# A change to a kernel

A Trainium2 kernel in raw Bass. Each change is traced through the code before it is run; then its result is given, and at the end why.

## The inputs

From the reference program:

~~~python
D_MODEL = 1024
BATCH = 1
SEQ = 1024
DEPTH = 1
DEC_BATCH = 8
DEC_SEQ = 8
PAST_LEN = 1024
PAGE_SIZE = 128
D_MIX = D_MODEL
HEAD_DIM = 64
H_GLA = (3 * D_MIX) // (8 * HEAD_DIM)
GLA_DK = HEAD_DIM // 2
GLA_DV = HEAD_DIM
GLA_LR = 16
GLA_GATE_NORM = 16.0
GLA_CHUNK = 64
GLA_W = H_GLA * GLA_DV
POOL_WIDTH = D_MIX // 4
POOL_WINDOWS = (2, 4, 8, 16)
POOL_GROUP = POOL_WIDTH // 4
POOL_HIST = 16 - 1
H_FOX = (3 * D_MIX) // (8 * HEAD_DIM)
FOX_W = H_FOX * HEAD_DIM
Q_BLOCK = 128
N_META = 16
EPS = 1e-6
SPLIT_SIZES = (H_GLA * GLA_DK, H_GLA * GLA_DK, GLA_W, GLA_LR, GLA_W,
               POOL_WIDTH, POOL_WIDTH,
               FOX_W, FOX_W, FOX_W, H_FOX, FOX_W)
D_IN = sum(SPLIT_SIZES)
SPLIT_IDX = tuple(sum(SPLIT_SIZES[:i + 1]) for i in range(len(SPLIT_SIZES) - 1))
kernel_name = "hymba_gla_pool_fox_step"
_drawn_inputs = setup_inputs
def setup_inputs(seed: int = 0) -> dict:
    key = jax.random.key(seed)
    ks = jax.random.split(key, 24)
    n_pages = PAST_LEN // PAGE_SIZE
    n_used = DEC_BATCH * n_pages
    n_phys = (n_used * 5) // 4
    nrm = jax.random.normal
    page_table = jax.random.permutation(ks[0], n_phys)[:n_used].reshape(DEC_BATCH, n_pages).astype(jnp.int32)
    fox_bias_base = jnp.linspace(1.0, 4.0, H_FOX)[None, :]
    return {
        "x_prompt": nrm(ks[1], (BATCH, SEQ, D_MODEL), jnp.float32),
        "x_sample": nrm(ks[2], (DEC_BATCH, DEC_SEQ, D_MODEL), jnp.float32),
        "cache_fox_k": nrm(ks[3], (DEPTH, n_phys, PAGE_SIZE, H_FOX, HEAD_DIM), jnp.float32),
        "cache_fox_v": nrm(ks[4], (DEPTH, n_phys, PAGE_SIZE, H_FOX, HEAD_DIM), jnp.float32),
        "cache_fox_logf": jax.nn.log_sigmoid(2.0 + 0.5 * nrm(ks[5], (DEPTH, n_phys, PAGE_SIZE, H_FOX), jnp.float32)),
        "state_gla": 0.5 * nrm(ks[6], (DEPTH, DEC_BATCH, H_GLA, GLA_DK, GLA_DV), jnp.float32),
        "state_pool": nrm(ks[7], (DEPTH, DEC_BATCH, POOL_HIST, POOL_WIDTH), jnp.float32),
        "page_table": page_table,
        "meta_tokens": nrm(ks[8], (N_META, D_MODEL), jnp.float32),
        "norm_pre": 1.0 + 0.05 * nrm(ks[9], (DEPTH, D_MODEL), jnp.float32),
        "norm_post": 1.0 + 0.05 * nrm(ks[10], (DEPTH, D_MODEL), jnp.float32),
        "w_in": nrm(ks[11], (DEPTH, D_MODEL, D_IN), jnp.float32) * D_MODEL ** -0.5,
        "gla_w_up": nrm(ks[12], (DEPTH, GLA_LR, H_GLA * GLA_DK), jnp.float32) * GLA_LR ** -0.5,
        "gla_b_gate": 0.1 * nrm(ks[13], (DEPTH, H_GLA * GLA_DK), jnp.float32),
        "gla_norm": 1.0 + 0.05 * nrm(ks[14], (DEPTH, GLA_DV), jnp.float32),
        "pool_w": nrm(ks[15], (DEPTH, 4, POOL_GROUP, POOL_GROUP), jnp.float32) * POOL_GROUP ** -0.5,
        "pool_scale": 1.0 + 0.1 * nrm(ks[16], (DEPTH, POOL_WIDTH), jnp.float32),
        "fox_b_f": fox_bias_base + 0.3 * nrm(ks[17], (DEPTH, H_FOX), jnp.float32),
        "w_out": nrm(ks[18], (DEPTH, D_MIX, D_MODEL), jnp.float32) * D_MIX ** -0.5,
    }
def setup_inputs(seed=0):
    import zlib
    import numpy as np
    out = dict(_drawn_inputs(seed))
    spreads = {}
    factors = {'cache_fox_logf': 3.956}
    for name, (base, spread) in spreads.items():
        noise = np.random.default_rng([zlib.crc32(name.encode()), seed]).standard_normal(out[name].shape)
        drawn = base * np.exp(spread * noise) if base else spread * noise
        out[name] = __import__('jax').numpy.asarray(drawn.astype(out[name].dtype))
    for name, factor in factors.items():
        out[name] = (out[name] * factor).astype(out[name].dtype)
    return out
~~~

## The kernel

This version passes the check below. Parts that the changes do not touch are left out, as marked.

~~~python
from contextlib import ExitStack
import concourse.bass as bass
from concourse import mybir
F32 = mybir.dt.float32
F32R = mybir.dt.float32r
BF16 = mybir.dt.bfloat16
I32 = mybir.dt.int32
ALU = mybir.AluOpType
ACT = mybir.ActivationFunctionType
AX = mybir.AxisListType
P = 128
D = 1024
KT = D // P
SEQ, NMETA = 1024, 16
NB, TS = 8, 8
LP = NMETA + SEQ
NS = NB * TS
NT = LP + NS
TH = NT // 3
NTILE = SEQ // P
# ... lines 21 to 23 left out
PAGE, NPAGE = 128, 8
PAST = PAGE * NPAGE
HIST = 15
CH = 64
# ... lines 28 to 46 left out
C_FK, C_FV, C_GG, C_PG, C_FG = 9, 14, 17, 20, 22
# ... lines 48 to 50 left out
GBLOCKS = [(NMETA + P * j, P) for j in range(NTILE)] + [(LP, NS), (0, NMETA)]
PIECES = [(NMETA, SLOT), (NMETA + SLOT, SLOT), (NMETA + 2 * SLOT, NT - NMETA - 2 * SLOT)]
def side_jobs():
# ... lines 54 to 61 left out
    for j in range(NTILE):
        if j:
            gla += [("out", j - 1)]
        gla += [("scores", j), ("state", 2 * j + 1), ("state", 2 * j + 2)]
    gla += [("sample_scores",), ("out", 7), ("sample_out",), ("sample_state", 0), ("sample_state", 1)]
    for c in range(4):
        s[9 + c] = gla[len(gla) * c // 4:len(gla) * (c + 1) // 4]
    s[13] = [("meansq", i, q) for i in range(3) for q in range(3)]
    s[14] = [("k_rows", t) for t in range(9)]
    s[16] = [("fv_rows", t) for t in range(9)]
    return s
STEPS = {1: (1, 10), 4: (2, 24), 5: (17, 24), 6: (14, 24), 8: (12, 24), 13: (8, 20), 14: (12, 24), 16: (6, 24)}
SIDE = side_jobs()
def p1_chunks(j):
    m = NMETA + P * (j + 1)
    n = -(-m // 512)
    edges = [(m * i // n + 15) // 16 * 16 for i in range(n)] + [m]
    return list(zip(edges[:-1], edges[1:]))
HALF = 512
P1_UNITS = [(j, c) for j in range(NTILE) for c in range(len(p1_chunks(j)))]
P2_UNITS = [(half, b) for half in range(2) for b in range(5 if half == 0 else 9)]
SAMPLE_THIRDS = [(0, 344), (344, 688), (688, 1024)]
def p2_shape(half, b):
    lo = NMETA + HALF * half
# ... lines 86 to 104 stand in the diff
        c0, c1 = p1_chunks(j)[c]
        return (c1 - c0) / 600 + 0.1
    for j, c in P1_UNITS:
        steps.append(([("S", ("P1", 0, j, c))], p1_cost(j, c), 0.0))
# ... lines 109 to 151 stand in the diff
        behind_samples += given == len(samples)
        if behind_samples > WO_BEHIND and k < KT:
            order.append(("W", k))
            if k:
                order.append(("X", k - 1))
            k += 1
        elif k == KT and n == len(steps) - 5:
            order.append(("X", KT - 1))
            order.append(("Y", ("proj", PROJ[0])))
        elif n == len(steps) - 2:
            order.append(("Y", ("proj", PROJ[1])))
    assert given == len(samples) and k == KT
    order.append(("V", behind))
    for n, t in enumerate(PROJ):
        if n >= 2:
            order.append(("Y", ("proj", t)))
        if n:
            order.append(("E", ("proj", PROJ[n - 1])))
        order.append(("S", ("proj", t)))
        if n == 0:
            order.append(("R", ("sum", 2, 1)))
    return order + [("E", ("proj", PROJ[-1]))]
# ... lines 174 to 176 left out
RING = [k for c in range(NCHUNK) for k in SIDE[c]] + [k for t, k in PLAN if t == "R"]
RI = {k: i for i, k in enumerate(RING)}
NSIDE = sum(len(SIDE[c]) for c in range(NCHUNK))
SUSERS = [k for t, k in PLAN if t == "S"]
SF = {k: i for i, k in enumerate(SUSERS)}
def slot_of(user):
    return SF[user] % 2
P1S = [k for k in SUSERS if k[0] == "P1"]
P2S = [k[1:] for k in SUSERS if k[0] == "P2"]
P2I = {k: i for i, k in enumerate(P2S)}
FULL2 = [k for k in P2S if k[2] > 0]
def adds_upto(p, half, b):
    return sum(k[2] > 0 for k in P2S[:P2I[p, half, b] + 1])
def build(nc, a, o):
    with ExitStack() as ctx:
        def sb(name, shape, dt=F32):
            return ctx.enter_context(nc.sbuf_tensor(name, shape, dt))
        def sem(name):
            return ctx.enter_context(nc.semaphore(name))
        YF = sb("YF", [P, 14 * NT])
        Y = YF[:, 0:8 * NT].rearrange("p (s t) -> p s t", t=NT)
        QK = YF[:, 8 * NT:14 * NT].rearrange("p (s t) -> p s t", t=NT)
        xrows = YF[:, 0:9 * D].rearrange("p (t n) -> p t n", n=D)
        VR = sb("VR", [P, 10, 384])
        ident = sb("ident", [P, P])
        identb = sb("identb", [P, P], BF16)
        causal = sb("causal", [P, CH])
        causal_s = sb("causal_s", [NS, NS])
        same_seq = sb("same_seq", [NS, NB])
        page_before = sb("page_before", [NS, NS])
        mask_T = sb("mask_T", [P, P], BF16)
        sel = sb("sel", [P, P], BF16)
        ones_k = sb("ones_k", [P, HD])
        nf_col = sb("nf_col", [P, 9, H])
        pmax = sb("pmax", [P, NTILE, 2, 3])
# ... lines 212 to 217 stand in the diff
        pool_w = sb("pool_w", [P, 2, P])
        small = sb("small", [P, 44])
        gpre = small[:, 0:8]
        bgate = small[:, 8:10]
        gnorm = small[:, 10:11]
        pscale = small[:, 11:13]
        eps = small[:, 13:14]
        one = small[:, 14:15]
        ssq = small[:, 15:24]
        nmax = small[:, 24:30]
        rsum = small[:, 30:34]
        rinv = small[:, 34:38]
        zstat = small[:, 38:40]
        zvar = small[:, 24:25]
        head_of = small[:, 40:44]
        ebend = sb("ebend", [P, 2, 25])
        gstate = sb("gstate", [P, 3, 2, DV])
        logf_t = sb("logf_t", [P, 9, H])
        f_sum = sb("f_sum", [H, NS])
        f_last = sb("f_last", [H, NB])
        q_odd = sb("q_odd", [P, H * P])
        ptab = sb("ptab", [1, NB * NPAGE], I32)
        pidx = sb("pidx", [NB * NPAGE, 1], I32)
        PS = ctx.enter_context(nc.psum_tensor("PS", [P, 8, 512], F32))
# ... lines 242 to 248 left out
        _, kpage, pagesB, kT, sprob, q_diag, sprobT0, junk, n3, PT, acc, m3, rec = stage(
# ... lines 250 to 254 left out
        wol_a, _, yh0, yl0, yh1, yl1, xres, zout, woh, wol_b, gpost = stage(
# ... lines 256 to 260 left out
        _, wuh, wul, _, low_h, low_l = stage(
            ("pad_c", [P, 2 * NT], F32), ("wuh", [P, GW], F32R), ("wul", [P, GW], F32R),
            ("pad_d", [P, 2 * NT - 2 * GW], F32), ("low_h", [P, NT], F32R), ("low_l", [P, NT], F32R))
        wo_raw_a, _, wo_raw_b = stage(("wo_raw_a", [P, 6, D], F32), ("pad_b", [P, 6 * NT + 8 * D], F32),
# ... lines 265 to 289 left out
        gstate_s = QK[:, 5, 0:2 * H * DV].rearrange("p (j h v) -> p j h v", j=2, h=H)
        es = QK[:, 5, 2 * H * DV:2 * H * DV + 2 * H]
        es_all = QK[:, 5, 2 * H * DV + 2 * H:2 * H * DV + 2 * H + NB * H].rearrange("p (a i) -> p a i", i=4)
        q_seq = VR[:, 9, :].rearrange("p (h t) -> p h t", h=H)
        k_out = RA[:, 0:9 * 384].rearrange("p (t n) -> p t n", n=384)
        gtmp = [E[:, 4, :], E[:, 5, :]]
        gate_parts = [(E[:, 0, :], E[:, 2, :]), (E[0:64 + H, 1, :], E[0:64 + H, 3, :])]
        squares = RA[:, 3 * D:4 * D]
        rstd, refine = RA[:, 4 * D:4 * D + 9], RA[:, 4 * D + 9:4 * D + 18]
        sprobT = [sprobT0[:, :, :], RA[:, 5 * NT:5 * NT + 9 * 96].rearrange("p (g q) -> p g q", q=96)]
        v_new = q_odd[0:TS, :].rearrange("p (a n) -> p a n", a=2)
        s_rows = VR[0:96, 9, 0:P]
        nf_d = nc.dram_tensor("minus_F", [NB, H, PAST + TS], F32, kind="Internal").ap()
        nfp_d = nc.dram_tensor("minus_Fp", [H, LP], F32, kind="Internal").ap()
        d_x = [sem(f"d_x{t}") for t in range(9)]
        d_gpre, d_const, d_poolw = sem("d_gpre"), sem("d_const"), sem("d_poolw")
        d_w = [sem("d_w0"), sem("d_w1")]
        d_hist, d_idx, d_lf, d_ptab = sem("d_hist"), sem("d_idx"), sem("d_lf"), sem("d_ptab")
        d_nf, d_fl, d_s0 = sem("d_nf"), sem("d_fl"), sem("d_s0")
        d_out = sem("d_out")
        d_pool_out, d_state_out, d_k_out = sem("d_pool_out"), sem("d_state_out"), sem("d_k_out")
        d_k, d_v = [sem(f"d_k{g}") for g in range(NPAGE)], [sem("d_v0"), sem("d_v1")]
        d_nfs, d_nfp, d_nfq = sem("d_nfs"), sem("d_nfp"), sem("d_nfq")
# ... lines 313 to 319 stand in the diff
        wg_done, whi_done, wlo_done = sem("wg_done"), sem("whi_done"), sem("wlo_done")
        low_high = sem("low_high")
        wup_zero, d_wup, wup_sel, wup_high, wup_low = (
            sem("wup_zero"), sem("d_wup"), sem("wup_sel"), sem("wup_high"), sem("wup_low"))
        in_full = sem("in_full")
        in_free = [sem("in_free0"), sem("in_free1")]
        ring_full = sem("ring_full")
        ring_free = [sem("ring_free0"), sem("ring_free1")]
        ring3_free = [sem(f"ring3_free{i}") for i in range(3)]
        s_full = sem("s_full")
        s_free = [sem("s_free0"), sem("s_free1")]
        act_step, dve_step = sem("act_step"), sem("dve_step")
        abs_done, ln_done, b_done, e_done, kd_sub, kd_exp = (
            sem("abs_done"), sem("ln_done"), sem("b_done"), sem("e_done"), sem("kd_sub"), sem("kd_exp"))
        negF_done, lf_full, lf_low = sem("negF_done"), sem("lf_full"), sem("lf_low")
        p1_done, pmax_low, n3_zero, n3_done = sem("p1_done"), sem("pmax_low"), sem("n3_zero"), sem("n3_done")
        exp_done, pv_done, acc_even = sem("exp_done"), sem("pv_done"), sem("acc_even")
        acc_odd = sem("acc_odd")
        o_free, rec_done, y_fin = sem("o_free"), sem("rec_done"), sem("y_fin")
        page_scanned, fnew_done = sem("page_scanned"), sem("fnew_done")
        kb_moved = sem("kb_moved")
        qheads_done = sem("qheads_done")
        pool_done, kdseq_done, s0_scaled = sem("pool_done"), sem("kdseq_done"), sem("s0_scaled")
# ... lines 343 to 359 left out
        def ring_take(pe, key):
            n, free, before = place(key)
            if before:
                pe.wait_ge(free, before)
# ... lines 364 to 371 left out
        def drained(eng, key):
            _, free, before = place(key)
            eng.wait_ge(free, before + 1)
# ... lines 375 to 385 left out
        def s_head(user, i):
            return PS[:, 2 * slot_of(user) + i, :]
        def s_taken(pe, user):
            if SF[user] < 2:
                return
            last = SUSERS[SF[user] - 2]
            if last[0] == "P1":
                pe.wait_ge(p1_done, P1S.index(last) + 1)
            elif last[0] == "P2":
                pe.wait_ge(exp_done, 2 * P2I[last[1:]] + 2)
            else:
                s_emptied(pe, last)
# ... lines 398 to 401 left out
        def head_rows(h):
            return slice(DK * (h % 4), DK * (h % 4) + DK)
        def group_rows(h):
            return slice(0, P) if h < 4 else slice(0, 64)
# ... lines 406 to 416 left out
        def acc_add(eng, unit, i, done):
            p, half, b = unit
            q0, n, w = p2_shape(half, b)
            lo = NMETA + HALF * half
            at = q0 - lo
            eng.wait_ge(exp_done, 2 * P2I[unit] + i + 1)
            eng.wait_ge(pv_done, P2I[p, half, 0] + 1)
            before = adds_upto(*unit) - 1
            if before:
                eng.wait_ge(done, before)
            mine = acc[0:w, half, i, at:at + n]
            eng.tensor_tensor(mine, mine, pt_buffer(unit)[0:w, i, 0:n], ALU.add).then_inc(done, 1)
# ... lines 429 to 432 left out
        def x_halves(i):
            t = XORDER[i]
            for half in range(2):
                ks = slice(4 * half, 4 * half + 4)
                src = PS[:, (6, 1)[i % 2] + half, :].rearrange("p (k t) -> p k t", t=P)
                yield 2 * i + half + 1, [(src[:, :, r0:r1], (slice(0, P), ks, slice(col, col + r1 - r0)))
# ... lines 439 to 452 left out
        for c in range(NCHUNK):
            W_COUNT.append((W_COUNT[c - 2] if c >= 2 else 0) + 16 * len(CHUNKS[c]))
        @block.sync
        def _(sp):
# ... lines 457 to 553 left out
            def store_rows(which, src, t, done):
                dp, ds = (o["fox_" + which + x].rearrange("z b t h d -> (z b t) (h d)") for x in "ps")
                if t < NTILE:
                    sp.dma_start(dp[P * t:P * t + P], src[:, t, :]).then_inc(done, 16)
                else:
                    sp.dma_start(dp[P * t:LP], src[0:NMETA, t, :]).then_inc(done, 16)
                    sp.dma_start(ds, src[NMETA:NMETA + NS, t, :]).then_inc(done, 16)
# ... lines 561 to 571 left out
            for b in range(NB):
                u = b % 2
                for g in range(NPAGE):
                    if b:
                        sp.wait_ge(ring_full, RI[("page_kT", b - 1, g // 4, 2)] + 1)
# ... lines 577 to 581 left out
                if b >= 2:
                    sp.wait_ge(ring_full, RI[("s_probsT", b - 2, 1)] + 1)
# ... lines 584 to 588 left out
            drained(sp, ("s_attend", NB - 1))
# ... lines 590 to 593 left out
            drained(sp, ("rows", 2))
            sp.dma_start(gpost[:, :], a["norm_post"][0:1, :].to_broadcast([P, D])).then_inc(d_post, 16)
            for n, t in enumerate(PROJ):
                m = P if t < NTILE else NS
                rows = slice(P * t, P * t + P)
                x, y = ((a["x_prompt"][0, rows], o["y_p"][0, rows]) if t < NTILE else
# ... lines 600 to 603 left out
                for half in range(2):
                    cols = slice(D // 2 * half, D // 2 * half + D // 2)
# ... lines 606 to 613 left out
        def _(pool):
            g = pool
            n = [0]
            def link(ins):
                n[0] += 1
                ins.then_inc(pool_step, 1)
                g.wait_ge(pool_step, n[0])
# ... lines 621 to 623 left out
            def keep(ap, pattern, base, mult, fill=0.0, op=ALU.is_ge, last=False):
                ins = g.affine_select(out=ap, in_=ap, compare_op=op, fill=fill, base=base, pattern=pattern,
                                      channel_multiplier=mult)
                if last:
                    ins.then_inc(consts_set, 1)
# ... lines 629 to 633 left out
            for m in (ident, identb):
                link(g.memset(m[:, :], 0.0))
                keep(m[:, :], [[-1, P]], 0, 1, 1.0, ALU.not_equal, last=m is identb)
# ... lines 637 to 641 left out
            for i in range(4):
                r = slice(64 * (i % 2), 64 * (i % 2) + 64)
# ... lines 644 to 650 left out
            g.memset(ones_row, 1.0).then_inc(consts_set, 1)
# ... lines 652 to 660 left out
            keep(causal[0:CH, :], [[1, CH]], 0, -1, last=True)
# ... lines 662 to 669 left out
            for r in (slice(0, 64), slice(64, P)):
# ... lines 671 to 676 left out
            link(g.memset(mask_T[:, :], 0.0))
            keep(mask_T[:, :], [[1, P]], 0, -1, NEG)
            link(g.memset(mask_neg[:, :], 0.0))
            keep(mask_neg[:, :], [[-1, P]], 0, 1, NEG)
# ... lines 681 to 684 left out
            keep(pq, [[0, 3], [0, 2], [1, TS]], 0, -1, 1.0, ALU.not_equal, last=True)
# ... lines 686 to 691 left out
            def load_values(b, i):
                u = b % 2
                if b >= 2 and i == 0:
                    drained(g, ("s_attend", b - 2))
# ... lines 696 to 710 left out
            for kind, key in PLAN:
                if kind == "L":
                    load_values(*key)
                elif kind == "N" and key < 2:
                    g.wait_ge(p1_done, (key + 1) * len(P1_UNITS))
# ... lines 716 to 724 left out
        def _(act):
# ... lines 726 to 751 left out
            def lf_high(t):
                cols = slice(TH * t, TH * t + TH)
# ... lines 754 to 789 left out
            def drain(key):
                kind = key[0]
                if kind == "gate":
                    _, g, t = key
# ... lines 794 to 819 left out
                elif kind == "pool":
                    _, i, q = key
# ... lines 822 to 848 left out
                elif kind == "meansq":
                    _, i, q = key
# ... lines 851 to 861 left out
            def store(c):
                src = chunk_psum(c)
                done = in_free[c % 2]
# ... lines 865 to 867 left out
                elif C_PV <= c < C_PV + 2:
# ... lines 869 to 873 left out
                    act.activation(thirds(pv), src, ACT.Copy).then_inc(done, 1)
# ... lines 875 to 877 left out
                elif C_FK <= c < C_FK + 3:
                    act.wait_ge(in_full, c + 1)
                    act.activation(thirds(QK[:, c - C_FK, :]), src, ACT.Copy).then_inc(done, 1)
                elif c in C_FQ:
# ... lines 882 to 884 left out
                    act.activation(thirds(QK[:, 3 + C_FQ.index(c), :]), src, ACT.Copy, scale=HD ** -0.5).then_inc(done, 1)
# ... lines 886 to 891 left out
                elif C_FV <= c < C_FV + 3:
# ... lines 893 to 896 left out
                    act.activation(thirds(Y[:, 5 + c - C_FV, :]), src, ACT.Copy).then_inc(done, 1)
# ... lines 898 to 940 left out
            def softmax_exp(user):
                if user[0] == "P2":
                    unit = user[1:]
                    p, half, b = unit
                    _, n_, w = p2_shape(half, b)
                    s_ready(act, user)
                    if b == 0:
                        if p:
                            act.wait_ge(ring_full, RI[("sum", p - 1, half)] + 1)
# ... lines 950 to 953 left out
                    for i in range(2):
                        act.activation(pt_buffer(unit)[0:w, i, 0:n_], s_head(user, i)[0:w, 0:n_], ACT.Exp,
# ... lines 956 to 967 left out
            def wo_high(k):
                if k == 0:
                    drained(act, ("s_attend", NB - 1))
                act.wait_ge(d_wo[k], 16)
                act.activation(woh[:, k, :], wo_raw[k], ACT.Copy).then_inc(wohi_done, 1)
            def y_high(n_):
# ... lines 974 to 977 left out
                else:
                    drained(act, ("s_outT", NB - 1))
# ... lines 980 to 982 left out
            for kind, key in PLAN:
# ... lines 984 to 989 left out
                elif kind == "S" and key[0] == "P2":
                    softmax_exp(key)
                elif kind != "R":
                    continue
                elif key[0] == "page_kT":
                    _, b, i, p = key
                    src = ring_ready(act, key)
                    act.activation(kT[:, b % 2, p, 512 * i:512 * i + 512], src, ACT.Copy).then_inc(freed(key), 1)
                elif key[0] == "s_scores" and key[2] == 2:
# ... lines 999 to 1002 left out
                elif key[0] == "s_probsT":
                    _, b, part = key
                    u = b % 2
                    src = ring_ready(act, key)
                    if part:
                        act.activation(sprobT[u][0:TS, NPAGE, :], src[0:TS, 384:480], ACT.Copy)
                    act.activation(sprobT[u][:, 4 * part:4 * part + 4, :],
                                   src[:, 0:384].rearrange("p (g q) -> p g q", g=4), ACT.Copy).then_inc(freed(key), 1)
                elif key[0] == "rows":
# ... lines 1012 to 1015 left out
        def _(dve):
# ... lines 1017 to 1046 left out
            def lf_rest(t):
                cols = slice(TH * t, TH * t + TH)
# ... lines 1049 to 1076 left out
            dve.wait_ge(consts_set, 1)
# ... lines 1078 to 1082 left out
            def split_heads(j):
                c0, m = GBLOCKS[j]
                if j >= 2:
                    dve.wait_ge(ring_full, RI[("out", j - 2)] + 1)
                for g, r, n_ in ((0, P, 4), (1, 64, 2)):
                    ins = dve.tensor_tensor(q_heads[j % 2][0:r, 4 * g:4 * g + n_, 0:m],
                                            E[0:r, g, c0:c0 + m][:, None, :].to_broadcast([r, n_, m]),
                                            head_of[0:r, 0:n_, None].to_broadcast([r, n_, m]), ALU.mult)
                ins.then_inc(qheads_done, 1)
            def drain(key):
# ... lines 1093 to 1120 left out
                elif kind == "scores":
                    j = key[1]
                    src = ring_ready(dve, key)
                    for i in range(2):
                        r = slice(CH * i, CH * i + CH)
# ... lines 1126 to 1140 left out
                elif kind == "sample_q":
# ... lines 1142 to 1145 left out
                    for j in range(2):
                        cols = slice(32 * j, 32 * j + 32)
# ... lines 1148 to 1154 left out
                elif kind == "sample_state":
# ... lines 1156 to 1161 left out
                    part = gstate_s[:, j]
                    dve.tensor_tensor(part, part, src[:, 0:H * DV].rearrange("p (h v) -> p h v", h=H),
                                      ALU.add).then_inc(freed(key), 1)
            def store(c):
                src = chunk_psum(c)
                done = in_free[c % 2]
                if c == C_LF:
                    lf_rest(2)
                elif C_GV <= c < C_GV + 3:
                    dve.wait_ge(in_full, c + 1)
                    dve.tensor_copy(thirds(Y[:, c - C_GV, :]), src).then_inc(done, 1)
                elif c == C_GKA:
# ... lines 1174 to 1176 left out
                    dve.tensor_tensor(thirds(E[:, 4, :]), thirds(E[:, 4, :]), src, ALU.mult).then_inc(done, 1)
                elif c == C_GQA:
                    dve.wait_ge(in_full, c + 1)
                    dve.scalar_tensor_tensor(out=thirds(E[:, 0, :]), in0=src, scalar=DK ** -0.5,
                                             in1=thirds(E[:, 0, :]), op0=ALU.mult, op1=ALU.mult).then_inc(done, 1)
                elif c == C_QKB:
# ... lines 1183 to 1187 left out
                    dve.scalar_tensor_tensor(out=thirds(E[0:64, 1, :]), in0=src[0:64], scalar=DK ** -0.5,
                                             in1=thirds(E[0:64, 1, :]), op0=ALU.mult, op1=ALU.mult).then_inc(done, 1)
# ... lines 1190 to 1199 left out
                elif c in GATES:
                    g = gtmp[GATES.index(c) % 2]
                    dve.wait_ge(gexp_done, GATES.index(c) + 1)
                    if c < C_FG:
# ... lines 1204 to 1207 left out
                        for t in range(3):
                            c0, c1 = max(TH * t, NMETA), TH * t + TH
                            yt = Y[:, c - C_GG, c0:c1]
                            ins = dve.tensor_tensor(yt, yt, src[:, t, c0 - TH * t:], ALU.mult)
# ... lines 1212 to 1216 left out
                    ins.then_inc(done, 1)
# ... lines 1218 to 1221 left out
            def pool_windows(i):
# ... lines 1223 to 1229 left out
                for v, pa, pb_, lead, n_ in ((pv, psA, psB, 1, LP), (hx[i], hA, hB, 2, HX)):
                    cut = (lambda x, r, s0, s1, ld=lead: x[r, s0:s1] if ld == 1 else x[r, :, s0:s1])
                    views.append((v, pa, pb_, n_, cut))
# ... lines 1233 to 1238 left out
                every, low, high = slice(0, P), slice(0, 64), slice(64, P)
                add("a", "v", every, 1)
                if i == 0:
                    add("b", "a", high, 2)
                    ends = ((low, "a", 2), (high, "b", 4))
                else:
# ... lines 1245 to 1247 left out
                    ends = ((low, "a", 8), (high, "b", 16))
                for r, which, w in ends:
# ... lines 1250 to 1257 left out
            def extra(c):
# ... lines 1259 to 1262 left out
                if c == 2:
# ... lines 1264 to 1267 left out
                    dve.wait_ge(consts_set, 2)
# ... lines 1269 to 1277 left out
                                           ).then_inc(b_done, 1)
                    link(dve.tensor_tensor_scan(fcum[:, 0:LP], ones_row[0:H, :], logf[:, 0:LP], 0.0, ALU.mult, ALU.add))
                if c == 3:
                    dve.wait_ge(e_done, 2)
                    for g, r in ((0, P), (1, 64)):
                        for s, e_, c0, c1, w in ((0, NMETA, 0, 1, NMETA), (NMETA, LP, 1, 17, CH), (LP, NT, 17, 25, TS)):
                            b = E[0:r, 4 + g, s:e_].rearrange("p (c t) -> p c t", t=w)
                            ins = dve.tensor_tensor(b, ebend[0:r, g, c0:c1, None].to_broadcast([r, c1 - c0, w]), b,
                                                    ALU.subtract)
                    ins.then_inc(kd_sub, 1)
                    dve.wait_ge(d_lf, 16)
                    for h in range(H):
                        dve.tensor_tensor_scan(page_F[:, h, :], ones_row[:, 0:PAGE], page_lf[:, :, h], 0.0,
                                               ALU.mult, ALU.add).then_inc(page_scanned, 1)
                if c == 4:
                    dve.wait_ge(consts_set, 3)
                    dve.tensor_scalar(ftmp[:, 0:LP], fcum[:, 0:LP], -1.0, None, ALU.mult).then_inc(negF_done, 1)
                if c == C_PV:
                    dve.wait_ge(consts_set, 4)
                if c in (C_PV, C_PV + 1):
                    pool_windows(c - C_PV)
                if c == C_PV + 1:
                    dve.wait_ge(d_fl, 16)
# ... lines 1301 to 1306 stand in the diff
                        y = Y[:, i, NMETA:NT]
                        dve.scalar_tensor_tensor(out=y, in0=y, scalar=gnorm[:, 0:1], in1=E[:, 3 + i, NMETA:NT],
                                                 op0=ALU.mult, op1=ALU.mult).then_inc(o_normed, 1)
                    dve.wait_ge(o_normed, 3)
            for c in range(1, NCHUNK + 1):
                w_scale(c + 2)
                store(c - 1)
                for key in SIDE[c - 1]:
                    drain(key)
                extra(c - 1)
            dve.wait_ge(gated, len(GATES))
            def sample_queries():
                dve.wait_ge(qdiag_zero, 1)
                chunk_stored(dve, C_FQ[2])
                for p_ in range(3):
                    for i in range(2):
                        r = slice(64 * i, 64 * i + 64)
                        ins = dve.tensor_copy(q_diag[r, p_, :, TS * i:TS * i + TS],
                                              QK[r, 3 + p_, LP:NT].rearrange("p (b t) -> p b t", t=TS))
                ins.then_inc(qdiag_done, 1)
            def row_max(user):
                _, p, j, c = user
                c0, c1 = p1_chunks(j)[c]
# ... lines 1330 to 1336 left out
                for i in range(2):
                    ins = dve.tensor_tensor_reduce(junk[:, n_ % 2, i, 0:c1 - c0], s_head(user, i)[:, 0:c1 - c0], nf_row[i][:, c0:c1],
                                                   1.0, -3e38, ALU.add, ALU.max, pmax[:, j, i, c:c + 1])
                ins.then_inc(p1_done, 1)
            def split_max(p):
                dve.wait_ge(n3_zero, 1)
                dve.wait_ge(p1_done, (p + 1) * len(P1_UNITS))
                if p:
                    drained(dve, ("rows", p - 1))
# ... lines 1346 to 1355 left out
            def finish(user):
# ... lines 1357 to 1364 left out
                for n_half, cols in enumerate((slice(0, D // 2), slice(D // 2, D))):
# ... lines 1366 to 1376 left out
            for kind, key in PLAN:
                if kind == "E":
                    finish(key)
                elif kind == "S" and key[0] == "P1":
                    row_max(key)
                elif kind == "N":
# ... lines 1383 to 1394 left out
                if kind != "R":
                    continue
                if key[0] == "sum":
                    _, p, half = key
# ... lines 1399 to 1404 left out
                elif key == ("page_kT", 0, 0, 0):
                    sample_queries()
                elif key[0] == "s_scores":
                    _, b, i = key
                    u = b % 2
                    c0, c1 = SAMPLE_THIRDS[i]
                    if i == 2:
                        c1 += TS
# ... lines 1413 to 1415 left out
                    dve.tensor_tensor_reduce(sprob[:, u, c0:c1], src[0:96, 0:c1 - c0], sprob[:, u, c0:c1], 1.0, -3e38,
                                             ALU.add, ALU.max, smax[:, u, i:i + 1]).then_inc(freed(key), 1)
                    if i == 2:
                        for k in range(3):
                            drained(dve, ("s_scores", b, k))
                        dve.tensor_reduce(nmax[0:96, u:u + 1], smax[:, u, :], AX.X, ALU.max, negate=True
                                          ).then_inc(smax_done, 1)
                elif key[0] == "s_attend":
# ... lines 1424 to 1430 left out
                elif key[0] == "s_outT":
                    src = ring_ready(dve, key)
                    c0 = LP + TS * key[1]
                    for i in range(2):
                        r = slice(64 * i, 64 * i + 64)
                        y = Y[r, 5:8, c0:c0 + TS]
# ... lines 1437 to 1440 left out
        def _(pe):
            pe.wait_ge(consts_set, 1)
# ... lines 1443 to 1462 left out
            def low_rank(t):
                cols = slice(TH * t, TH * t + TH)
                for k in range(KT):
                    both = (PS[0:64, 0, 0:TH], wh[:, 0, k, 0:64], xh[:, k, cols])
                    rest = (PS[0:32, 0, 0:TH], wh[:, 0, k, 0:32], xl[:, k, cols])
                    if k:
                        pe.matmul(*rest, start=False, stop=False)
                    ins = pe.matmul(*both, start=(k == 0), stop=(k == KT - 1))
                    if k == 0:
                        pe.matmul(*rest, start=False, stop=False)
                ins.then_inc(in_full if t == 2 else lf_full, 1)
            def first_chunks():
                rows_at = {(0, 3): 6, (0, 7): 7}
                for t in range(3):
# ... lines 1477 to 1488 left out
                    cols = slice(TH * t, TH * t + TH)
# ... lines 1490 to 1498 left out
            def project_in(c):
# ... lines 1500 to 1503 left out
                first, last = STEPS.get(c - 1, (3, 3 * KT))
                given = 0
                for t in range(3):
                    cols = slice(TH * t, TH * t + TH)
                    m = chunk_width(c)
                    out = PS[0:m, 3 * (c % 2) + t, 0:TH]
                    for k in range(KT):
# ... lines 1511 to 1517 left out
                        upto = len(jobs) * (min(max(step, first), last) - first) // (last - first)
                        for key in jobs[given:upto]:
                            side(key)
                        given = upto
            def side(key):
                kind = key[0]
                out = ring_take(pe, key)
                if kind == "gate":
                    _, g, t = key
# ... lines 1527 to 1530 left out
                    cols = slice(TH * t, TH * t + TH)
# ... lines 1532 to 1538 left out
                elif kind == "page_prefix":
                    pe.wait_ge(page_scanned, H)
                    pe.wait_ge(consts_set, 3)
# ... lines 1542 to 1547 left out
                elif kind == "v_rows":
                    b = key[1]
                    col, m = GBLOCKS[b]
                    if b == 0:
                        pe.wait_ge(consts_set, 4)
# ... lines 1553 to 1566 left out
                elif kind == "pool":
                    _, i, q = key
# ... lines 1569 to 1583 left out
                elif kind == "state":
# ... lines 1585 to 1591 left out
                    rows = slice(r0, r0 + m)
                    kd = kd_meta if c == 0 else kd_rows[rows, b, :]
                    for h in range(H):
                        ins = pe.matmul(out[head_rows(h), DV * (h // 4):DV * (h // 4) + DV],
                                        kd[:, DK * h:DK * h + DK], VR[rows, b, DV * h:DV * h + DV],
                                        start=True, stop=True)
                elif kind == "scores":
                    j = key[1]
                    pe.wait_ge(qheads_done, j + 1)
                    for h in range(H):
                        r = group_rows(h)
                        for i in range(2):
                            c0 = NMETA + P * j + CH * i
                            ins = pe.matmul(out[CH * i:CH * i + CH, CH * h:CH * h + CH], E[r, 2 + h // 4, c0:c0 + CH],
                                            q_heads[j % 2][r, h, CH * i:CH * i + CH], start=True, stop=True)
                elif kind == "out":
                    j = key[1]
                    drained(pe, ("scores", j))
# ... lines 1610 to 1655 left out
                elif kind == "meansq":
                    _, i, q = key
# ... lines 1658 to 1660 left out
                elif kind in ("k_rows", "fv_rows"):
                    t = key[1]
                    src = QK if kind == "k_rows" else Y[:, 5:8, :]
                    last = C_FK if kind == "k_rows" else C_FV
                    if t == 0:
                        chunk_stored(pe, last + 1)
                        chunk_stored(pe, last + 2)
# ... lines 1668 to 1676 left out
            def page_kT(key):
                _, b, i, p = key
# ... lines 1679 to 1684 left out
            def sample_scores(key):
                _, b, i = key
                c0, c1 = SAMPLE_THIRDS[i]
                for n_ in range(c0 // 512, (c1 - 1) // 512 + 1):
                    for p_ in range(3):
                        drained(pe, ("page_kT", b, n_, p_))
                out = ring_take(pe, key)
                pe.wait_ge(qdiag_done, 1)
                for p_ in range(3):
                    ins = pe.matmul(out[32 * p_:32 * p_ + 32, 0:c1 - c0], q_diag[:, p_, b, :],
                                    kT[:, b % 2, p_, c0:c1], start=True, stop=True)
                if i == 2:
                    at = slice(c1 - c0, c1 - c0 + TS)
# ... lines 1698 to 1702 left out
            def sample_probsT(key):
                _, b, part = key
# ... lines 1705 to 1707 left out
                for g in range(4):
                    c0 = PAGE * (4 * part + g)
                    ins = pe.transpose(out[:, 96 * g:96 * g + 96], sprob[:, u, c0:c0 + PAGE], ident[0:96, 0:96])
                if part:
                    ins = pe.transpose(out[0:TS, 384:480], sprob[:, u, PAST:PAST + TS], ident[0:96, 0:96])
                ins.then_inc(ring_full, 1)
            def sample_attend(key):
                b = key[1]
                u = b % 2
                drained(pe, ("s_probsT", b, 0))
                drained(pe, ("s_probsT", b, 1))
                out = ring_take(pe, key)
                pe.wait_ge(d_v[u], 16 * (NPAGE + 1) * (b // 2 + 1))
                for g in range(NPAGE + 1):
                    for p_ in range(3):
                        cols, qs = slice(P * p_, P * p_ + P), slice(32 * p_, 32 * p_ + 32)
                        v = v_pages[u][:, g, cols] if g < NPAGE else v_new[:, u, cols]
                        pt = sprobT[u][:, g, qs] if g < NPAGE else sprobT[u][0:TS, g, qs]
                        ins = pe.matmul(out[32 * p_:32 * p_ + 32, 0:P], pt, v, start=(g == 0), stop=(g == NPAGE))
                ins.then_inc(ring_full, 1)
            def sample_outT(key):
                drained(pe, ("s_attend", key[1]))
# ... lines 1730 to 1735 stand in the diff
                q0 = NMETA + P * j
                d0 = max(c0, q0)
                s_taken(pe, user)
                if SF[user] == 1:
                    chunk_stored(pe, NCHUNK - 1)
                for i in range(2):
                    rows = slice(64 * i, 64 * i + 64)
# ... lines 1743 to 1751 stand in the diff
                q0, n_, w = p2_shape(half, b)
                d1 = min(P * b + P, q0 + n_) - q0
                s_taken(pe, user)
                drained(pe, ("rows", p))
                for i in range(2):
                    rows = slice(64 * i, 64 * i + 64)
                    pe.matmul(s_head(user, i)[0:w, 0:n_], QK[rows, p, P * b:P * b + w], QK[rows, 3 + p, q0:q0 + n_],
                              start=True, stop=False)
                for i in range(2):
                    rows = slice(64 * i, 64 * i + 64)
# ... lines 1762 to 1770 stand in the diff
                q0, n_, w = p2_shape(half, b)
                at = q0 - NMETA - HALF * half
                last = 4 if half == 0 else 8
                if b == 0 and (p or half):
                    pe.wait_ge(o_free, 2 * p + half)
                for i in range(2):
                    pe.wait_ge(exp_done, 2 * P2I[unit] + i + 1)
                    h = 2 * p + i
                    ins = pe.matmul(PS[64 * i:64 * i + 64, 4, at:at + n_], VR[0:w, b, HD * h:HD * h + HD],
                                    pt_buffer(unit)[0:w, i, 0:n_], start=(b == 0), stop=(b == last))
                ins.then_inc(pv_done, 1)
            def prob_sums(key):
                _, p, half = key
                out = ring_take(pe, key)
                n_ = adds_upto(p, half, 4 if half == 0 else 8)
                pe.wait_ge(acc_even, n_)
                pe.wait_ge(acc_odd, n_)
                for i in range(2):
                    ins = pe.matmul(out[64 * i:64 * i + 64, :], ones_k[:, :], acc[:, half, i, :], start=True, stop=True)
                ins.then_inc(ring_full, 1)
            def max_rows(key):
                out = ring_take(pe, key).bitcast(BF16)
                pe.wait_ge(n3_done, key[1] + 1)
                for j in range(NTILE):
                    ins = pe.transpose(out[:, P * j:P * j + P], n3[:, j, :], identb[:, :])
                ins.then_inc(ring_full, 1)
            def project_out(user):
# ... lines 1798 to 1805 left out
                for half in range(2):
                    cols = slice(512 * half, 512 * half + 512)
# ... lines 1808 to 1812 left out
            for kind, key in PLAN:
                if kind == "V":
                    attend(key)
                elif kind == "S" and key[0] == "P1":
                    top_scores(key)
                elif kind == "S" and key[0] == "P2":
                    key_scores(key)
                elif kind == "S":
                    project_out(key)
                elif kind != "R":
                    continue
                elif key[0] == "page_kT":
                    page_kT(key)
                elif key[0] == "s_scores":
                    sample_scores(key)
                elif key[0] == "s_probsT":
                    sample_probsT(key)
                elif key[0] == "s_attend":
                    sample_attend(key)
                elif key[0] == "s_outT":
                    sample_outT(key)
                elif key[0] == "sum":
                    prob_sums(key)
                elif key[0] == "rows":
# ... lines 1837 to 1844 left out
def kernel(**inputs):
# ... lines 1846 to 1858 left out
    return tuple(r.results[0][f"out_{name}_dram"] for name, _ in OUTPUTS)
~~~

## The check

Each version is built for the chip and then run in the instruction-level simulator with its race detector on. The run must end, and the outputs must be finite and agree with the reference within bounds. A version can fail by a data race, a semaphore race, a deadlock, NaN or inf, wrong values, a read of memory that it has not written, or a refusal by the build. The simulator fills memory that was never written with NaN and refuses most reads of bytes that still belong to an earlier tile.

## Change 1, to the kernel above

~~~diff
--- before.py
+++ after.py
@@ -86,19 +86,23 @@
     hi = lo + HALF
     q0 = max(lo, P * b)
     return q0, hi - q0, min(P, hi - P * b)
-def sample_steps():
-    steps = []
+def sample_bunches():
+    bunches = []
     for b in range(NB):
-        keys = [("R", ("page_kT", b, i, p), 0.4) for i in range(2) for p in range(3)]
-        scores = [("R", ("s_scores", b, i), 0.65) for i in range(3)]
-        before = [("R", ("s_probsT", b - 1, 0), 0.5), ("R", ("s_probsT", b - 1, 1), 0.6),
-                  ("R", ("s_attend", b - 1), 2.0), ("R", ("s_outT", b - 1), 0.2)] if b else []
+        keys = [("R", ("page_kT", b, i, p), 0.45) for i in range(2) for p in range(3)]
+        scores = [("R", ("s_scores", b, i), 0.6) for i in range(3)]
+        turns = [("R", ("s_probsT", b - 1, 0), 0.45), ("R", ("s_probsT", b - 1, 1), 0.55)] if b else []
+        attend = [("R", ("s_attend", b - 1), 2.0)] if b else []
         loads = [("L", (b + 1, i), 0.0) for i in range(3)] if 1 <= b < NB - 1 else []
-        steps += keys[:2] + before[:1] + keys[2:4] + before[1:2] + keys[4:] + before[2:3]
-        steps += loads[:1] + scores[:1] + loads[1:2] + scores[1:2] + loads[2:] + scores[2:] + before[3:]
+        back = [("R", ("s_outT", b - 2), 0.2)] if b > 1 else []
+        bunches.append(back + keys[:2] + turns[:1])
+        bunches.append(keys[2:4] + turns[1:])
+        bunches.append(keys[4:])
+        bunches.append(attend + loads[:1] + scores[:1])
+        bunches.append(loads[1:] + scores[1:])
     last = NB - 1
-    return steps + [("R", ("s_probsT", last, 0), 0.5), ("R", ("s_probsT", last, 1), 0.6),
-                    ("R", ("s_attend", last), 2.0), ("R", ("s_outT", last), 0.2)]
+    bunches.append([("R", ("s_outT", last - 1), 0.2), ("R", ("s_probsT", last, 0), 0.5), ("R", ("s_probsT", last, 1), 0.6)])
+    return bunches + [[("R", ("s_attend", last), 2.0)], [("R", ("s_outT", last), 0.2)]]
 def plan():
     steps = []
     def p1_cost(j, c):
@@ -109,43 +113,50 @@
     steps.append(([("N", 0)], 0.0, 3.0))
     steps.append(([("R", ("rows", 0))], 0.0, 1.5))
     soon, later = [], []
-    behind = None
+    behind, rest = None, []
     for p in range(3):
         ahead = list(P1_UNITS) if p < 2 else []
         for n, (half, b) in enumerate(P2_UNITS):
             now, soon, later = soon, later, []
+            sums = [item for item in now if item[0] == "R" and item[1][0] == "sum"]
+            now = rest + [item for item in now if item not in sums]
+            rest = []
             cost = p2_shape(half, b)[1] / 240 + 0.2
             now.append(("S", ("P2", p, half, b)))
+            upto = len(P1_UNITS) - round(len(P1_UNITS) * max(0, 1 - (n + 1) / 10))
+            while ahead and len(P1_UNITS) - len(ahead) < upto:
+                j, c = ahead.pop(0)
+                if now[-1][1][0] == "P2":
+                    now.append(("S", ("P1", p + 1, j, c)))
+                else:
+                    rest.append(("S", ("P1", p + 1, j, c)))
+                cost += p1_cost(j, c)
+                if not ahead:
+                    soon.append(("N", p + 1))
+                    later.append(("R", ("rows", p + 1)))
             if behind:
                 now.append(("V", behind))
                 if behind[2] == (4 if behind[1] == 0 else 8):
                     later.append(("R", ("sum", behind[0], behind[1])))
+            now += sums
             behind = (p, half, b)
-            upto = len(P1_UNITS) - round(len(P1_UNITS) * max(0, 1 - (n + 1) / 10))
-            while ahead and len(P1_UNITS) - len(ahead) < upto:
-                j, c = ahead.pop(0)
-                now.append(("S", ("P1", p + 1, j, c)))
-                cost += p1_cost(j, c)
-                if not ahead:
-                    soon.append(("N", p + 1))
-                    later.append(("R", ("rows", p + 1)))
             steps.append((now, cost, 0.0))
     assert not soon and not later
-    samples = sample_steps()
+    samples = sample_bunches()
     ends = len(P1_UNITS) + 2 + 2 * len(P2_UNITS) - SAMPLES_EARLY
     whole = sum(c for _, c, _ in steps[:ends])
-    given, spent, all_samples = 0, 0.0, sum(c for _, _, c in samples)
+    given, spent, all_samples = 0, 0.0, sum(c for some in samples for _, _, c in some)
     order, done, k, behind_samples = [], 0.0, 0, 0
     for n, (items, cost, least) in enumerate(steps):
         order += items
         done += cost
         here = 0.0
         while n >= 2 and given < len(samples) and (
-                here < least or n + 1 >= ends or spent + samples[given][2] / 2 < all_samples * done / whole):
-            kind, key, c = samples[given]
-            order.append((kind, key))
-            spent += c
-            here += c
+                here < least or n + 1 >= ends or spent + sum(c for _, _, c in samples[given]) / 2 < all_samples * done / whole):
+            for kind, key, c in samples[given]:
+                order.append((kind, key))
+                spent += c
+                here += c
             given += 1
             if n + 1 >= ends and len(samples) - given < 4:
                 break
@@ -212,6 +223,8 @@
         nm, nm_r = sb("nm", [P, NTILE, 2]), sb("nm_r", [P, NTILE, 2])
         smax = sb("smax", [96, 2, 3])
         mask_neg = sb("mask_neg", [P, P], BF16)
+        ident_h, mask_neg_h = sb("ident_h", [P, 2, P], BF16), sb("mask_neg_h", [P, 2, P], BF16)
+        mask_T_h = sb("mask_T_h", [P, 2, P], BF16)
         pick_q = sb("pick_q", [TS, 96], BF16)
         mask_new = sb("mask_new", [TS, TS], BF16)
         block_mean = sb("block_mean", [P, P])
@@ -313,7 +326,7 @@
         d_bias = [sem("d_bias0"), sem("d_bias1")]
         d_wo = [sem(f"d_wo{k}") for k in range(KT)]
         d_post, d_xres, d_y = sem("d_post"), sem("d_xres"), sem("d_y")
-        consts_set, pool_step = sem("consts_set"), sem("pool_step")
+        consts_set, pool_step, halves_done = sem("consts_set"), sem("pool_step"), sem("halves_done")
         wz = sem("wz")
         sq_done, rms_done, xs_done = sem("sq_done"), sem("rms_done"), sem("xs_done")
         xt_full, xhi_done, xlo_done = sem("xt_full"), sem("xhi_done"), sem("xlo_done")
@@ -1301,6 +1314,13 @@
                     fs = f_sum[:, :].rearrange("h (b t) -> h b t", t=TS)
                     dve.tensor_tensor(fs, f_last[:, :, None].to_broadcast([H, NB, TS]), fs, ALU.subtract
                                       ).then_inc(fnew_done, 1)
+                if c == 14:
+                    dve.wait_ge(consts_set, 4)
+                    for out, full in ((ident_h, identb), (mask_neg_h, mask_neg), (mask_T_h, mask_T)):
+                        for part in range(2):
+                            rows = slice(64 * part, 64 * part + 64)
+                            for to in range(2):
+                                dve.tensor_copy(out[64 * to:64 * to + 64, part, :], full[rows, :]).then_inc(halves_done, 1)
                 if c == 13:
                     dve.wait_ge(orstd_done, 3)
                     for i in range(3):
@@ -1730,6 +1750,7 @@
                 out = ring_take(pe, key)
                 pe.transpose(out[:, 0:96], s_rows, ident[0:96, 0:96]).then_inc(ring_full, 1)
             chunk_stored(pe, NCHUNK - 2)
+            pe.wait_ge(halves_done, 12)
             def top_scores(user):
                 _, p, j, c = user
                 c0, c1 = p1_chunks(j)[c]
@@ -1743,9 +1764,11 @@
                     ins = pe.matmul(s_head(user, i)[:, 0:c1 - c0], QK[rows, 3 + p, q0:q0 + P], QK[rows, p, c0:c1],
                                     start=True, stop=(d0 >= c1))
                 if d0 < c1:
-                    for i in range(2):
-                        ins = pe.matmul(s_head(user, i)[:, d0 - c0:c1 - c0], identb[:, :], mask_neg[:, d0 - q0:c1 - q0],
-                                        start=False, stop=True)
+                    for part in range(2):
+                        for i in range(2):
+                            rows = slice(64 * i, 64 * i + 64)
+                            ins = pe.matmul(s_head(user, i)[:, d0 - c0:c1 - c0], ident_h[rows, part, :],
+                                            mask_neg_h[rows, part, d0 - q0:c1 - q0], start=False, stop=(part == 1))
                 ins.then_inc(s_full, 1)
             def key_scores(user):
                 _, p, half, b = user
@@ -1762,9 +1785,11 @@
                     ins = pe.matmul(s_head(user, i)[0:w, 0:n_], sel[rows, 0:w], m3[rows, p % 2, q0 - NMETA:q0 - NMETA + n_],
                                     start=False, stop=(d1 <= 0))
                 if d1 > 0:
-                    for i in range(2):
-                        ins = pe.matmul(s_head(user, i)[0:w, 0:d1], identb[:, 0:w], mask_T[:, q0 - P * b:q0 - P * b + d1],
-                                        start=False, stop=True)
+                    for part in range(2):
+                        for i in range(2):
+                            rows = slice(64 * i, 64 * i + 64)
+                            ins = pe.matmul(s_head(user, i)[0:w, 0:d1], ident_h[rows, part, 0:w],
+                                            mask_T_h[rows, part, q0 - P * b:q0 - P * b + d1], start=False, stop=(part == 1))
                 ins.then_inc(s_full, 1)
             def attend(unit):
                 p, half, b = unit
~~~

### Trace

1. The diff by hunk.
- `sample_steps` becomes `sample_bunches`: sample jobs come in groups, and `s_outT b` moves to the head of iteration b+2. It touches the ring order `RI`, `s_rows`, `sprob`, `sprobT`, `kT`, `v_pages`.
- `plan`: P1 units follow the P2 unit directly, a second P1 goes to `rest`, "V" comes after them and sums come last. It touches `SUSERS`, `SF`, `slot_of` (banks 0-3), `p1_done`, `exp_done`, `pv_done`.
- The sample loop hands out whole bunches.
- New SBUF tensors `ident_h`, `mask_neg_h`, `mask_T_h`, each [128, 2, 128] bf16.
- New semaphore `halves_done`.
- DVE `extra(14)`: 12 copies.
- PE waits `halves_done >= 12`.
- `top_scores` and `key_scores`: each K=128 mask matmul becomes two K=64 matmuls.

2. Space. The growth is 3 × 512 B per partition. The stage lines are left out, so no total can be formed.

3. The copies. `mask_T` and `mask_neg` are written by `keep` without `last`, and the next increment of `consts_set` is at `keep(pq, ..., last=True)`. The printed increments are identb (1), `ones_row` (2), causal (3) and pq (4). `dve.wait_ge(consts_set, 4)` fits that count, and lines between are partly left out. The copies number 3 × 2 × 2 = 12, each to its own region, which matches `pe.wait_ge(halves_done, 12)`. Each has one SBUF input of 64 partitions starting at 0 or 64, so no two of these copies can form the two-input quadrant hang. `extra(14)` runs in the chunk loop, before any PLAN work that waits on PE.

4. The mask arithmetic. `ident_h[64*to+r, part, m] = identb[64*part+r, m]`, and the masks are laid out the same way. For either head i, part 0 adds mask rows 0-63 to output rows 0-63 and part 1 adds rows 64-127. The sum equals the old product. With w = 16 at (0, 4), part 1 selects identity rows 64-127, columns 0-15, all zero, so it adds nothing. All start flags are False on columns already written with `start=True`. Both operands start at partition 64·i. Head 0 writes bank 2·slot and head 1 bank 2·slot+1, so in `top_scores` and `key_scores` each bank now gets writes from one row tile only.

5. The P1 distribution. With m = 16+128(j+1), the chunk counts are 1,1,1,2,2,2,2,3, so there are 14 units. `upto` for n = 0..9 is 1, 3, 4, 6, 7, 8, 10, 11, 13, 14. Steps n = 1, 3, 6, 8 pop two units and the second goes to `rest`, which opens the next step. The order of units is kept. At n = 9 `now` is [unit 12, P2, unit 13], and `rest` is empty afterwards. "N" lands at n = 10 and "rows" at n = 11, both after all 14 units, so `p1_done >= (p+1)*14` is reachable. `s_taken` follows `SUSERS` for any order.

6. The sums. `sum(p,0)` is queued at n = 5 and placed at the end of n = 7, after P2 (1,2). `sum(p,1)` is queued at n = 0 of p+1 and placed at the end of n = 2, after V(p+1,0,1). Does `attend` at b == 0 block before it? V(p,1,0) is issued at n = 6 and waits `o_free >= 2p+1`, ahead of `sum(p,0)` at n = 7. Counting again: P2_UNITS has half 0 at n = 0-4, so `behind = (p,0,4)` is issued at n = 5 and appended to `later`. At n = 6 the rotation moves it to `soon`, and at n = 7 to `now`. V(p,1,0) sits at n = 6. The old code has the same n = 6 and n = 7 placement, so `o_free` cannot come from the sum's drain. Its increment is left out. What is new is only the shift of the sum to the end of its step. ACT waits for `sum(p-1, half)` at P2 (p, half, 0): `sum(p-1,1)` at n = 2 precedes (p,1,0) at n = 5, and `sum(p-1,0)` precedes (p,0,0). No cycle follows from the printed lines.

7. `s_rows` has one buffer, `VR[0:96, 9, 0:P]`. The new order per iteration b is outT(b-2), kT ×2, probsT(b-1,0), kT ×2, probsT(b-1,1), kT ×2, attend(b-1), scores. DVE writes `s_rows` when it drains attend(b-1), and PE reads it at outT(b-1) at the start of iteration b+1. The next write is the drain of attend(b), later in b+1, after `ring_ready` on `ring_full >= RI[attend b]+1`. Only PE increments `ring_full`, on the producing instruction, and outT(b-1) has a lower index. The skill's page "TensorE: Matmul & The Clock Gate" states that matmuls complete in program order, so the read is over before the write. The tail runs attend(6), outT(6), attend(7), outT(7). The read is guarded by `drained(pe, ("s_attend", key[1]))`.

8. The rest of the sample order. Relative to the old list, keys, probsT, attend, loads and scores keep their order, and only `s_outT` crosses two or so items: it was last in iteration b+1 and is now first in b+2, which is the same list position. In old iteration b the last item is outT(b-1). In the new one outT(b-1) is first of b+1. The flat sequence is therefore identical apart from `loads[2]` moving ahead of `scores[1]`. "L" items are not ring jobs, and `load_values(b+1, 0)` still follows attend(b-1), which it drains.

9. The asserts. There are 5·8+3 = 43 bunches. `ends` = 44 − `SAMPLES_EARLY` out of 58 steps. From n+1 ≥ ends the loop empties to three left if more remain and then gives one per step, as before with the last items; `given == len(samples)` holds. The last three bunches now carry five jobs, so the tail may shift by a step. `WO_BEHIND` is left out, so `k == KT` and the slot at `len(steps) - 5` cannot be counted. If k reached 8 after that slot, ("X", 7) would be dropped.

10. Buffers now reused earlier. V(behind) follows up to two more S users. `pt_buffer(unit)` is written by the exp of P2 n while V(n-1) reads the previous buffer. The old order already had S P2 n before V(n-1), and ACT's guard lines are left out. A new risk is `acc`: the sum now follows V and P2 of its step, while `acc[:, half]` is separate per half and its rewrite waits on the sum's `ring_full` index. PE waits for `p1_done` or `exp_done` of the user two back: at [P2 n, P1] the P1 waits for the user before P2 n only, which stands earlier on DVE or ACT. At [rest P1, P2 n] the rest unit waits for exp of P2 n-1, and V(n-2) has already been issued.

11. Weighing. The masks are exact, the counts agree, and the ring order of samples is unchanged. No printed line shows a fault. The riskiest new accesses are the reads of `mask_neg_h` and `mask_T_h`, closed by `pe.wait_ge(halves_done, 12)`, and the `s_rows` reuse, closed by `ring_full`. The remaining doubt lies in unseen guards under the later V and sum, and in SBUF space. A pass is the forecast.

Verdict before the run: it passes the check (chance of passing: 70 in 100).

### Result

The version passed the check. It also gave the right result on a Trainium2 chip.

## Why change 1 passed

A near version failed with a data race:

~~~text
PsumBankConflict: PSUM bank conflict (core 0): PE WRITE(PS) and the earlier PE WRITE(PS) both use PSUM bank 0, partitions 0-31, and nothing orders them: the earlier instruction is PE instruction #2475 and engine PE is only synchronized with PE instructions through #2400. PSUM collision: two Tensor Engine matmuls from different row tiles (stationary operands at SBUF partitions 0 and 64, tiling mode 64x128) write the same PSUM bank quadrant (partitions 0-127 and 0-127) without ordering. The PE array runs different row tiles of one tiling mode concurrently; on trn2 this is NRT error 1004 (PSUM_COLLISION) at 4 or more fp32 columns per matmul and silently wrong sums at 1-2 columns.
[cut]
~~~

From that version to this one (the hunks that bear on the fault; one other is left out):

~~~diff
--- before.py
+++ after.py
@@ -224,4 +224,6 @@
         smax = sb("smax", [96, 2, 3])
         mask_neg = sb("mask_neg", [P, P], BF16)
+        ident_h, mask_neg_h = sb("ident_h", [P, 2, P], BF16), sb("mask_neg_h", [P, 2, P], BF16)
+        mask_T_h = sb("mask_T_h", [P, 2, P], BF16)
         pick_q = sb("pick_q", [TS, 96], BF16)
         mask_new = sb("mask_new", [TS, TS], BF16)
@@ -1313,4 +1315,11 @@
                     dve.tensor_tensor(fs, f_last[:, :, None].to_broadcast([H, NB, TS]), fs, ALU.subtract
                                       ).then_inc(fnew_done, 1)
+                if c == 14:
+                    dve.wait_ge(consts_set, 4)
+                    for out, full in ((ident_h, identb), (mask_neg_h, mask_neg), (mask_T_h, mask_T)):
+                        for part in range(2):
+                            rows = slice(64 * part, 64 * part + 64)
+                            for to in range(2):
+                                dve.tensor_copy(out[64 * to:64 * to + 64, part, :], full[rows, :]).then_inc(halves_done, 1)
                 if c == 13:
                     dve.wait_ge(orstd_done, 3)
@@ -1742,4 +1751,5 @@
                 pe.transpose(out[:, 0:96], s_rows, ident[0:96, 0:96]).then_inc(ring_full, 1)
             chunk_stored(pe, NCHUNK - 2)
+            pe.wait_ge(halves_done, 12)
             def top_scores(user):
                 _, p, j, c = user
@@ -1757,7 +1767,7 @@
                     for part in range(2):
                         for i in range(2):
-                            rows = slice(64 * (i ^ part), 64 * (i ^ part) + 64)
-                            ins = pe.matmul(s_head(user, i)[:, d0 - c0:c1 - c0], identb[rows, :],
-                                            mask_neg[rows, d0 - q0:c1 - q0], start=False, stop=(part == 1))
+                            rows = slice(64 * i, 64 * i + 64)
+                            ins = pe.matmul(s_head(user, i)[:, d0 - c0:c1 - c0], ident_h[rows, part, :],
+                                            mask_neg_h[rows, part, d0 - q0:c1 - q0], start=False, stop=(part == 1))
                 ins.then_inc(s_full, 1)
             def key_scores(user):
@@ -1778,7 +1788,7 @@
                     for part in range(2):
                         for i in range(2):
-                            rows = slice(64 * (i ^ part), 64 * (i ^ part) + 64)
-                            ins = pe.matmul(s_head(user, i)[0:w, 0:d1], identb[rows, 0:w],
-                                            mask_T[rows, q0 - P * b:q0 - P * b + d1], start=False, stop=(part == 1))
+                            rows = slice(64 * i, 64 * i + 64)
+                            ins = pe.matmul(s_head(user, i)[0:w, 0:d1], ident_h[rows, part, 0:w],
+                                            mask_T_h[rows, part, q0 - P * b:q0 - P * b + d1], start=False, stop=(part == 1))
                 ins.then_inc(s_full, 1)
             def attend(unit):
~~~

The exposed place is the split of each K=128 mask matmul into two K=64 matmuls. The rule, stated in the near version's message and in the Trainium skill's page "PSUM — Partial Sum Buffer", is that two TensorE writes from different row tiles of one tiling mode into one bank and quadrant collide, and queue order does not separate them.

The near version used `rows = slice(64 * (i ^ part), 64 * (i ^ part) + 64)`. Head 0 then took operands from partition 0 in part 0 and from partition 64 in part 1, both into `s_head(user, 0)`, which is bank 0 for slot 0. That matches "partitions 0 and 64, tiling mode 64x128" on bank 0. The pair is likely in the first `top_scores` user; the message does not name it.

This version keeps `rows = slice(64 * i, 64 * i + 64)`, so in `top_scores` and `key_scores` bank `2 * slot_of(user) + i` is written only from partition 64·i. The 12 copies make that possible by placing both halves on both partition ranges of `ident_h`, `mask_neg_h` and `mask_T_h`. `pe.wait_ge(halves_done, 12)` orders them before the first read. The earlier kernel had no such pair, since `identb[:, :]` spans all 128 rows. The run on a Trainium2 chip also gave the right result.

The trace in hindsight. Step 4 decided it: each score bank is written from one row tile. Step 11 ranked the mask reads and `s_rows` as riskiest and left this conflict out.

Step 8, "`s_outT` crosses two or so items", is false: it crosses none, as the same step then shows.

Step 10, "up to two more S users", is false: one more. The `rest` unit already preceded that V in the old order.

Steps 2, 3, 6, 9 and 10 rested on left-out lines (stage sizes, `consts_set` increments, the `o_free` increment, `WO_BEHIND`, ACT's guards). The pass settles that SBUF space suffices, that the plan's assert holds, and that the later V and sums are guarded.

To carry over. When a K=128 matmul is split into K=64 parts, list for each PSUM bank the start partition of every matmul's operands. Two row tiles of one tiling mode writing one bank and quadrant collide unless a wait or an explicit drain orders them.
